# A change to a kernel

A Trainium2 kernel in raw Bass. Each change is traced through the code before it is run; then its result is given, and at the end why.

## The inputs

From the reference program:

~~~python
D_MODEL = 1024
BATCH = 1
SEQ = 1024
DEPTH = 2
CHUNK = 64
HEAD_DIM = 64
N_MIXERS = 2
SWA_Q_HEADS = 16
SWA_KV_HEADS = 4
SWA_WINDOW = 128
SWA_WIN_CHUNKS = SWA_WINDOW // CHUNK
FOX_HEADS = 16
FOX_QBLOCK = 128
D_FF = -(-8 * D_MODEL // (3 * 256)) * 256
ROPE_THETA = 10000.0
RMS_EPS = 1e-6
NEG_INF = -1e30
N_A_LAYERS = (DEPTH + 1) // 2
N_B_LAYERS = DEPTH // 2
kernel_name = "hybrid_swa_sink_fox_trunk"
_drawn_inputs = setup_inputs
def setup_inputs(seed: int = 0) -> dict:
    key = jax.random.key(seed)
    ks = jax.random.split(key, 16)
    f32 = jnp.float32
    D = D_MODEL
    swa_in_w = (SWA_Q_HEADS + 2 * SWA_KV_HEADS) * HEAD_DIM
    fox_in_w = 3 * FOX_HEADS * HEAD_DIM + FOX_HEADS
    x = jax.random.normal(ks[0], (BATCH, SEQ, D), f32)
    norm_mix = 1.0 + 0.05 * jax.random.normal(ks[1], (DEPTH, D), f32)
    norm_ffn = 1.0 + 0.05 * jax.random.normal(ks[2], (DEPTH, D), f32)
    swa_w_in = jax.random.normal(ks[3], (N_A_LAYERS, D, swa_in_w), f32) * D ** -0.5
    swa_sinks = jax.random.normal(ks[4], (N_A_LAYERS, SWA_Q_HEADS), f32)
    swa_w_out = jax.random.normal(ks[5], (N_A_LAYERS, SWA_Q_HEADS * HEAD_DIM, D), f32) * (SWA_Q_HEADS * HEAD_DIM) ** -0.5
    fox_w_in = jax.random.normal(ks[6], (N_B_LAYERS, D, fox_in_w), f32) * D ** -0.5
    fox_f_bias = (jnp.linspace(1.0, 6.0, FOX_HEADS, dtype=f32)[None, :]
                  + 0.1 * jax.random.normal(ks[7], (N_B_LAYERS, FOX_HEADS), f32))
    fox_w_out = jax.random.normal(ks[8], (N_B_LAYERS, FOX_HEADS * HEAD_DIM, D), f32) * (FOX_HEADS * HEAD_DIM) ** -0.5
    ffn_w_gate_up = jax.random.normal(ks[9], (DEPTH, D, 2 * D_FF), f32) * D ** -0.5
    ffn_w_down = jax.random.normal(ks[10], (DEPTH, D_FF, D), f32) * D_FF ** -0.5
    norm_final = 1.0 + 0.05 * jax.random.normal(ks[11], (D,), f32)
    return {"x": x, "norm_mix": norm_mix, "norm_ffn": norm_ffn,
            "swa_w_in": swa_w_in, "swa_sinks": swa_sinks, "swa_w_out": swa_w_out,
            "fox_w_in": fox_w_in, "fox_f_bias": fox_f_bias, "fox_w_out": fox_w_out,
            "ffn_w_gate_up": ffn_w_gate_up, "ffn_w_down": ffn_w_down,
            "norm_final": norm_final}
def setup_inputs(seed=0):
    import zlib
    import numpy as np
    out = dict(_drawn_inputs(seed))
    spreads = {}
    factors = {'swa_sinks': 8.0}
    for name, (base, spread) in spreads.items():
        noise = np.random.default_rng([zlib.crc32(name.encode()), seed]).standard_normal(out[name].shape)
        drawn = base * np.exp(spread * noise) if base else spread * noise
        out[name] = __import__('jax').numpy.asarray(drawn.astype(out[name].dtype))
    for name, factor in factors.items():
        out[name] = (out[name] * factor).astype(out[name].dtype)
    return out
~~~

## The kernel

This version passes the check below. Parts that the changes do not touch are left out, as marked.

~~~python
import numpy as np
from contextlib import ExitStack
import concourse.bass as bass
from concourse import mybir
FP32 = mybir.dt.float32
F32R = mybir.dt.float32r
BF16 = mybir.dt.bfloat16
ALU = mybir.AluOpType
ACT = mybir.ActivationFunctionType
AX = mybir.AxisListType
P = 128
SEQ = 1024
# ... lines 13 to 15 left out
HALF = SEQ // 2
HD = 64
CHUNK = 64
# ... lines 19 to 21 left out
D_FF = 2816
FT = D_FF // P
# ... lines 24 to 26 left out
D_REST = FT - KD * DG
# ... lines 28 to 34 left out
def trunk(nc, x, norm_mix, norm_ffn, swa_w_in, swa_sinks, swa_w_out, fox_w_in, fox_f_bias, fox_w_out,
          w_gate_up, w_down, norm_final, rope, masks, out):
    ctx = ExitStack()
    with ctx:
# ... lines 39 to 51 left out
        fox_loads = [[[at(f"fox_{w}{e}_{n}", k, [P, SEQ], F32R) for w, k in zip(("q_hi", "q_lo", "k"), ks)]
                      for e, ks in enumerate(heads)] + [at(f"fox_v_{n}", kv, [P, TT, P]) if kv else None]
                     for n, heads, kv in (("even", ((60, 124, 132), (120, 128, 52)), 136),
                                          ("odd", ((64, 68, 72), (76, 80, 84)), 48),
                                          ("first", ((142, 146, 150), (158, 162, 166)), None))]
# ... lines 57 to 85 left out
        p1_keep = at("p1_keep", 84, [P, HALF])
        p5_keep = at("p5_keep", 86, [P, HALF])
# ... lines 88 to 132 left out
        eps_c = small("eps_c", [P, 1])
        warm = small("warm", [P, 1])
# ... lines 135 to 146 left out
        psum = nc.alloc_psum_tensor("psum", [P, 8 * HALF], FP32)
        bank = [psum[:, i * HALF:(i + 1) * HALF] for i in range(8)]
# ... lines 149 to 151 left out
        hid_scr = nc.dram_tensor("hid_scr", [P, FT, SEQ], FP32).ap()
# ... lines 153 to 206 left out
        prod_a = sem("prod_a")
        prod_b = sem("prod_b")
        p1_kept = sem("p1_kept")
        p5_kept = sem("p5_kept")
        p57_kept = sem("p57_kept")
        u2_kept = sem("u2_kept")
        c_done = sem("c_done")
# ... lines 214 to 236 left out
        x_stored = sem("x_stored")
        x_back = [sem(f"x_back{i}") for i in range(4)]
        out_t = sem("out_t")
        out_ready = [sem(f"out_ready{i}") for i in range(2)]
        out_stored = [sem(f"out_stored{i}") for i in range(2)]
        C_A0 = 0
        C_O0 = C_A0 + SWA_IN
        C_F0 = C_O0 + 2 * KD
        C_A1 = C_F0 + KD
        C_O1 = C_A1 + FOX_IN
        C_F1 = C_O1 + 2 * KD
        C_END = C_F1 + KD
        def wait(eng, s, value):
            if not (isinstance(value, int) and value <= 0):
                eng.wait_ge(s, value)
        NP = 7
        P_BANK = (0, 2, 1, 3, 0, 1, 3)
        S_OF = {2: 0, 3: 1, 4: 2, 5: 3}
        D_PAIRS = (3, 0, 1, 2)
        D_SET_TICK = (33, 35, 37, 45, 51, 52)
        D_W_TICK = (53, 54)
        D_CHAIN = (0, 1, 0, 1, 1, 0, 1)
        D_BEFORE = {2: 0, 3: 1, 4: 3, 5: 2, 6: 4}
        D_TO = ((0, 0), (0, 0), (1, 1), (0, 1), (1, 1), (0, 1), (1, 0))
        D_SUM = {2: 0, 3: 1, 4: 2, 5: 3}
        D_SLOT = (0, 1, 2, 3, 0, 1, 2, 3, 0, 1, 2, 3, 0, 2)
        NORM_SEQ = {(0, None): 0, (1, 0): 1, (1, 1): 2, (2, None): 3, (3, 0): 4, (3, 1): 5, (4, None): 6}
        SQ_USED = (0, 14, 30, 44, 60)
        def norm_ssq(k):
            return bank[5] if k else start_ssq
        def start_ps(t):
            return psum[:, t % 4 * D:(t % 4 + 1) * D].rearrange("p (k q) -> p k q", q=P)
        def norm_tiles(part):
            return range(TT) if part is None else range(4 * part, 4 * part + 4)
        def norm_cols(part):
# ... lines 272 to 278 stand in the diff
            if i in S_OF:
                return a_sum[S_OF[i]][:, :, :]
            strip, k0 = {0: (0, 0), 1: (0, KH), 6: (1, KH)}[i]
            return a_raw[q][:, strip, k0:k0 + KH, :]
        def d_split(c):
            return c // 28, c % 28 // 4, c % 4
        def d_bank(c):
            g, i, w = d_split(c)
            return bank[4 * D_CHAIN[i] + w]
        def d_last_use(n):
            return max((m for m in range(n) if D_SLOT[m] == D_SLOT[n]), default=None)
        def d_loads(layer, n):
            per_layer = len(range(n % 4, DSTEPS, 4))
            return 16 * (per_layer * layer + n // 4 + 1)
        def d_summed_at(layer, g, i, w):
            return 16 * (DG * layer + g) + 4 * D_SUM[i] + w + 1
        def k_half(tile, odd):
            return tile[:, :, :].rearrange("p (k t) n -> p t k n", t=2)[:, odd]
        def d_operand(g, i, w):
            if i in (2, 3, 5):
                return a_sum[w][:, :, :]
            if i == 4:
                return d_diff[w % 2][:, :, :]
            return k_half(d_odd[g][w] if i == 6 else d_even[w], 0 if i == 1 else 1)
        def out_bank(t):
            b = (0, 2, 6)[t % 3]
            return psum[:, b * HALF:b * HALF + D]
        def half(h):
            return slice(h * HALF, (h + 1) * HALF)
        def apart(eng):
            eng.nop(nofuse=True)
        block = ctx.enter_context(nc.Block())
        class Attention:
            def __init__(self, name):
                self.name, self.fox = name, name == "fox"
# ... lines 314 to 380 left out
        def a_done(a, pi, i, first):
            if i == 0:
                return None if first else (pi - 1 if a.fox else 2 * pi - 1, 1, a.steps - 1)
# ... lines 384 to 415 left out
        def fox_operands(u, b):
            return fox_loads[2 if isinstance(u, int) and u == 0 else b]
        def fox_v_of(b):
            return fox_loads[b][2]
        def fox_cum(u, e):
            return cum_all[2 if isinstance(u, int) and u == 0 and e == 0 else e]
# ... lines 422 to 430 left out
        def _(sp):
            def load_w(c, p, src, n=KD, into=w_raw):
                wait(sp, w_split, c - 1)
# ... lines 434 to 444 left out
            def load_heads(a, u, b):
                wait(sp, a.max_done, 2 * a.steps * (u - 1))
# ... lines 447 to 455 left out
            def load_cum(a, u):
                for e in range(2):
                    wait(sp, a.max_done, a.count(u - 1, e, a.steps - 1) + 1)
                    sp.dma_start(fox_cum(u, e)[:, :], cum_scr[bass.ds(2 * u + e, 1), :].to_broadcast([P, SEQ]))\
                        .then_inc(cum_in[e], 16)
            def load_v(a, u, b):
                wait(sp, a.pv_done, a.groups * (u - 1))
                sp.dma_start(fox_v_of(b)[:, :, :], fox_v[bass.ds(u * P, P), :, :]).then_inc(a.v_in[b], 16)
            def swap_halves(c):
                sp.wait_ge(evac_done, 2 * c + 2)
                wait(sp, c_ready, c)
# ... lines 467 to 481 left out
            def load_a(layer, j, q):
                r = FT * layer + j
                wait(sp, a_low, NP * (r - 1))
                sp.dma_start(a_raw[q][:, 0, :, :], strip(gu_view[layer], j)).then_inc(a_loaded[q], 16)
                sp.dma_start(a_raw[q][:, 1, :, :], strip(gu_view[layer], FT + j)).then_inc(a_loaded[q], 16)
            def store_hid(layer, j, q):
                sp.wait_ge(hid_done, 2 * (FT * layer + j + 1))
# ... lines 489 to 493 left out
            def load_ffn(layer, c0, stored_x):
# ... lines 495 to 503 left out
                load_a(layer, FT - 2, 0)
                store_hid(layer, FT - 5, 1)
                load_a(layer, FT - 1, 1)
                store_hid(layer, FT - 4, 0)
                store_hid(layer, FT - 3, 1)
                load_down(layer, c0, stored_x)
            def load_down(layer, c0, stored_x):
                last, base = FT * layer + FT - 1, DP * layer
# ... lines 512 to 519 left out
                def load_block(n):
# ... lines 521 to 527 left out
                    if (m := d_last_use(n)) is None:
                        sp.wait_ge(*prod_at(last, D_SLOT[n]))
# ... lines 530 to 534 left out
                def load_d(m):
                    load_w(c0 + m, m % 2, view[:, KD * DG:FT, m * P:(m + 1) * P], D_REST, dw_raw)
                def load_x(i):
                    sp.dma_start(x_t[:, 2 * i:2 * i + 2, :], x_scr[:, 2 * i:2 * i + 2, :]).then_inc(x_ffn[i], 16)
                sp.wait_ge(a_low, NP * last)
# ... lines 540 to 544 left out
                store_hid(layer, FT - 2, 0)
                sp.wait_ge(a_low, NP * (last + 1))
# ... lines 547 to 551 left out
                sp.wait_ge(*prod_at(last, 4))
                for w in range(4):
                    load_odd(0, w)
                store_hid(layer, FT - 1, 1)
                load_x(0)
                for q in range(2):
                    sp.wait_ge(hid_stored[q], 16 * (FT // 2 * (layer + 1)))
                load_x(1)
                sp.wait_ge(*prod_at(last, 6))
# ... lines 561 to 680 left out
        def _(pool):
# ... lines 682 to 709 left out
            def weight_sums(r, q):
# ... lines 711 to 713 left out
                for n, (dst, in0, in1, op) in enumerate(((0, a10, a11, ALU.add), (1, a00, a10, ALU.subtract),
                                                         (2, a_sum[0][:, :, :], a00, ALU.subtract),
                                                         (3, a01, a_sum[2][:, :, :], ALU.subtract))):
                    wait(pool, a_low, NP * (r - 1) + 3 + n)
                    wait(pool, a_summed, 4 * r + n)
                    nc.gpsimd.tensor_tensor(a_sum[dst][:, :, :], in0, in1, op).then_inc(a_summed, 1)
            def ffn_sums(layer):
                weight_sums(FT * layer + 1, 1)
                with pool.Fori(1, FT // 2) as i:
                    for q in range(2):
                        weight_sums(FT * layer + 2 * i + q, q)
            def down_sums(layer):
                base, last = DP * layer, FT * layer + FT - 1
                pool.wait_ge(a_low, NP * (last + 1))
                for g in range(DG):
                    for i in (2, 3, 4, 5):
                        for w in range(4):
# ... lines 731 to 738 left out
                            elif i == 3:
                                pool.wait_ge(d_alow, before + 4 * 2 + 1)
                                dst, in0, in1, op = a_sum[w][:, :, :], a_sum[w][:, :, :], k_half(even, 0), ALU.subtract
                            elif i == 4:
                                if w >= 2:
                                    pool.wait_ge(d_alow, before + 4 * 4 - 1)
                                elif g:
                                    pool.wait_ge(d_alow, before - 28 + 4 * 4 + 3)
                                else:
                                    pool.wait_ge(c_done, 4 * (last + 1))
# ... lines 749 to 755 left out
            def sum_squares_out(g):
                used = SQ_USED[g]
                for j in range(2 * KD):
# ... lines 759 to 762 left out
                    wait(pool, sq_used, used)
# ... lines 764 to 769 left out
            def sum_squares(g):
                def pair(i, first):
                    for p in range(2):
                        for h in range(2):
# ... lines 774 to 776 left out
                            if first and p == 0:
# ... lines 778 to 784 left out
            def rope_cosine(c):
                pool.wait_ge(evac_done, 2 * c + 2)
                wait(pool, c_ready, c)
# ... lines 788 to 806 left out
            weight_sums(FT, 0)
# ... lines 808 to 812 left out
        def _(act):
            def high(c, p):
                if isinstance(c, int) and c < SWA_IN:
# ... lines 816 to 818 left out
                wait(act, mm_done, 2 * c - 2)
                nc.scalar.activation(w_hi[p][:, :, :], w_raw[p][:, :, :], ACT.Copy).then_inc(w_high, 1)
            def d_high(c, p, n=D_REST):
                act.wait_ge(w_loaded[p], 8 * (c - p) + 16)
                wait(act, mm_done, 2 * c - 2)
                nc.scalar.activation(dw_hi[p][:, 0:n, :], dw_raw[p][:, 0:n, :], ACT.Copy).then_inc(w_high, 1)
            def norm_root(k, part=None):
# ... lines 826 to 830 left out
                nc.scalar.activation(nat_y[:, c], norm_ssq(k)[:, c], ACT.Sqrt, bias=eps_c[:, :], scale=1.0 / D)\
                    .then_inc(sd_done, 1)
            def norm_spread(k, part=None):
                rstd = rstd_ffn if k % 2 else rstd_lin
                for h in range(2) if part is None else (part,):
                    act.wait_ge(bc_done, 2 * k + h + 1)
                    nc.scalar.activation(rstd[:, half(h)], bank[6 + h], ACT.Copy).then_inc(rstd_ready, 1)
            def part_high_of(p, before, scale, s, value):
                act.wait_ge(s, value)
                wait(act, stored[p], 16 * (before - p))
                nc.scalar.activation(part_hi[p][:, :], work_c[:, :], ACT.Copy, scale=scale).then_inc(part_high, 1)
            def value_copy(p, n, into, before=None):
                if before is not None:
                    act.wait_ge(stored[p], before)
                for h in range(2):
                    act.wait_ge(part_t, 2 * n + h + 1)
                    nc.scalar.activation(into[p][:, half(h)], bank[4 + h], ACT.Copy).then_inc(value_high, 1)
# ... lines 848 to 851 left out
            def values_high(g):
                act.wait_ge(wv_in[g], 16)
                nc.scalar.activation(wv_hi[g][:, :, :], wv_raw[g][:, :, :], ACT.Copy).then_inc(wv_high, 1)
            def value_tile(n):
                g, t = n // TT, n % TT
                act.wait_ge(value_mm, n + 1)
                nc.scalar.activation(value_out[n % 4][:, :], bank[4 + n % 4], ACT.Copy, scale=nat_y[:, t:t + 1])\
# ... lines 859 to 880 left out
            def probs_high(a, u, e, s):
# ... lines 882 to 885 left out
                wait(act, a.pv_done, a.groups * u + g - 1)
# ... lines 887 to 889 left out
                if a.fox:
                    for dst, src in fox_pieces(blocks, tb, fox_p[e][par]):
                        last = nc.scalar.activation(dst, src, ACT.Copy)
                    last.then_inc(a.p_act, 1)
                else:
                    nc.scalar.activation(swa_p[par][:, :], tb, ACT.Copy).then_inc(a.p_act, 1)
            def result_high(a, u, e, s):
                g = a.group(s)
                act.wait_ge(a.pv_done, a.groups * u + g + 1)
                if a.fox:
                    apart(act)
                    nc.scalar.activation(o_hi[g // 2][:, bass.ds(u, 1), g % 2 * 2 * P:(g % 2 + 1) * 2 * P],
                                         bank[O_BANK][:, 0:2 * P].unsqueeze(1), ACT.Copy).then_inc(a.oh_done, 1)
                else:
                    nc.scalar.activation(swa_out(o_hi, u, s), swa_result(), ACT.Copy).then_inc(a.oh_done, 1)
            def pair_act(a, pi, first, last):
                for i in range(2 * a.steps):
# ... lines 907 to 910 left out
                    if done := a_done(a, pi, i, first):
# ... lines 912 to 928 left out
            def update_out(c0, g, layer):
                k, r0 = g + 1, FT * layer
                for j in range(2 * KD):
# ... lines 932 to 937 left out
                    elif j >= 2:
# ... lines 939 to 942 left out
                    if 0 <= j - 2 < NP:
                        weight_high(r0, 0, j - 2)
# ... lines 945 to 948 left out
                    if j == KD + 4:
                        block_high(layer, 0)
                    if j == KD + 5:
                        block_high(layer, 1)
            def update_ffn(c0, k, c_next=None):
                def pair(i, ahead):
                    for p in range(2):
                        c, m = c0 + 2 * i + p, 2 * i + p
                        for h in range(2):
# ... lines 958 to 960 left out
                            nc.scalar.activation(dst, x_t[:, bass.ds(m, 1), half(h)], ACT.Copy,
# ... lines 962 to 967 left out
                        elif c_next:
# ... lines 969 to 972 left out
            def weight_high(r, q, i):
                if i in S_OF:
                    act.wait_ge(a_summed, 4 * r + i - 1)
                elif i != 1:
                    act.wait_ge(a_loaded[q], 16 * (r - q) + 32)
                wait(act, *prod_at(r - 1, i))
                nc.scalar.activation(a_hi[i][:, :, :], a_block(q, i), ACT.Copy).then_inc(a_high, 1)
            def block_high(layer, i):
                src = (n00, n10, b_full[2], b_full[3], b_full[4], n11, b_full[6])[i]
                if i < 2 or i == 5:
                    act.wait_ge(n_done, 4 * layer + (1, 2, 0, 0, 0, 4)[i])
                if i >= 2:
                    act.wait_ge(t_dve, 4 * layer + (0, 0, 1, 2, 3, 4, 4)[i])
                nc.scalar.activation(b_hi[i][:, :, :], src[:, :, :], ACT.Copy).then_inc(b_high, 1)
            def set_part_high(layer, k):
                act.wait_ge(set_in[k], 16 * (layer + 1))
                nc.scalar.activation(set_hi[k][:, :], set_full[k][:, :], ACT.Copy).then_inc(set_high, 1)
            def down_weight_high(layer, c):
                g, i, w = d_split(c)
                if c >= NP:
                    act.wait_ge(d_prod, DP * layer + c - NP + 1)
                else:
                    act.wait_ge(*prod_at(FT * layer + FT - 1, c))
                if i in D_SUM:
                    act.wait_ge(d_summed, d_summed_at(layer, g, i, w))
                elif i == 6:
                    act.wait_ge(d_odd_in[g], 64 * (layer + 1))
                else:
                    act.wait_ge(d_even_in[w], 16 * (DG * layer + g + 1))
                nc.scalar.activation(a_hi[c % NP][:, :, :], d_operand(g, i, w), ACT.Copy).then_inc(d_ahigh, 1)
            def down_block_high(layer, n):
                act.wait_ge(d_block_in[n % 4], d_loads(layer, n))
                nc.scalar.activation(b_hi[D_SLOT[n]][:, :, :], d_full[D_SLOT[n]][:, :, :], ACT.Copy).then_inc(d_bhigh, 1)
            def down_act(layer, c0):
                for c in range(DP):
                    if c % 4 == 2 and c // 4 + 2 < DSTEPS:
                        down_block_high(layer, c // 4 + 2)
                    if c + NP < DP:
                        down_weight_high(layer, c + NP)
                    if c in D_SET_TICK:
                        set_part_high(layer, D_SET_TICK.index(c))
# ... lines 1014 to 1036 stand in the diff
                    down_weight_high(layer, 2)
                act.wait_ge(*prod_at(r, 4))
                wait(act, c_done, 4 * r)
# ... lines 1040 to 1045 stand in the diff
                    down_weight_high(layer, 3)
                    down_weight_high(layer, 4)
                act.wait_ge(c_done, 4 * r + 3)
                nc.scalar.activation(gate_out[q][:, half(1)], gate_out[q][:, half(1)], ACT.Silu).then_inc(silu_done, 1)
                if not last:
                    weight_high(r + 1, 1 - q, 6)
                else:
                    down_weight_high(layer, 5)
                    down_weight_high(layer, 6)
            def ffn(layer, c0, k):
                r0 = FT * layer
                norm_root(k, 1)
# ... lines 1058 to 1072 stand in the diff
                ps, here = start_ps(t), (slice(None), slice(None), slice(t * P, (t + 1) * P))
                act.wait_ge(xin_t, t + 1)
                nc.scalar.activation(h_hi[here], ps, ACT.Copy)
                nc.scalar.activation(x_t[here], ps, ACT.Copy).then_inc(start_copy, 1)
                if t == 3:
                    high(0, 0)
            high(1, 1)
            act.wait_ge(start_copy, TT)
            act.dma_start(x_scr[:, :, :], x_t[:, :, :]).then_inc(x_stored, 16)
            norm_root(0)
            norm_spread(0)
            for c in range(SWA_IN - SWA_V):
                high(c + 2, c % 2)
            high(12, 0)
            nc.scalar.activation(warm[:, :], eps_c[:, :], ACT.Exp)
            own = [t[:, :, :].rearrange("p t d -> p (t d)") for t in swa_own]
            value_copy(0, 0, own)
            high(13, 1)
            value_copy(1, 1, own)
            act.wait_ge(x_stored, 16)
            attention(swa)
            update_out(C_O0, 0, 0)
            ffn(0, C_F0, 1)
            update_ffn(C_F0, 1, C_A1)
            norm_root(2)
            norm_spread(2)
            act.wait_ge(gate_in, 32)
            nc.scalar.activation(wf_hi, wf_raw[:, :, :], ACT.Copy).then_inc(gate_w, 1)
            def fox_in_pair(i, scale, first=False):
                for p in range(2):
                    m = 2 * i + p
                    c = C_A1 + m
                    high(c + 2, p)
                    if not (first and p == 0):
                        store_part(1 - p, m - 1, fox_qk, m - 1)
# ... lines 1108 to 1120 left out
            nc.scalar.activation(warm[:, :], eps_c[:, :], ACT.Exp)
# ... lines 1122 to 1132 left out
            for t in range(1, TT, 2):
                act.wait_ge(out_t, t + 1)
                nc.scalar.activation(out_tile[t][:, :], out_bank(t), ACT.Copy, scale=nat_y[:, t:t + 1])\
# ... lines 1136 to 1139 left out
        def _(dve):
# ... lines 1141 to 1225 left out
            def probs_copy(a, u, e, s):
                g = a.group(s)
                if a.fox and s:
                    wait(dve, a.pv_done, a.groups * u + g - 1)
# ... lines 1230 to 1233 left out
                if not a.fox and s % 2:
                    wait(dve, a.pv_done, a.groups * u + g - 1)
# ... lines 1236 to 1247 left out
            def pair_dve(a, pi, first, last):
                for i in range(2 * a.steps):
# ... lines 1250 to 1257 left out
                    if done := a_done(a, pi, i, first):
# ... lines 1259 to 1279 left out
            def update_out(c0, layer, back, k):
                for j in range(2 * KD):
# ... lines 1282 to 1290 left out
                    if 0 <= j - 2 < NP:
                        weight_low(FT * layer, 0, j - 2)
# ... lines 1293 to 1312 left out
                    if m < KD - 2 or c_next:
                        d_low(c0 + m + 2, m % 2, D_REST if m < KD - 2 else KD)
                    if c_next and m:
                        low_part(m - 1)
                if c_next:
                    low_part(KD - 1)
            def weight_low(r, q, i):
                dve.wait_ge(a_high, NP * r + i + 1)
                V.tensor_tensor(a_lo[i][:, :, :], a_block(q, i), a_hi[i][:, :, :].bitcast(FP32), ALU.subtract)\
                    .then_inc(a_low, 1)
            def block_low(layer, i, src):
                dve.wait_ge(b_high, NP * layer + i + 1)
                V.tensor_tensor(b_lo[i][:, :, :], src[:, :, :], b_hi[i][:, :, :].bitcast(FP32), ALU.subtract)\
                    .then_inc(b_low, 1)
            def normed(layer, k, dst, kh, h):
                for j in range(KH):
                    m = KH * kh + j
                    last = V.scalar_tensor_tensor(out=dst[:, j, :], in0=x_t[:, m, half(h)],
                                                  scalar=gains[:, k, m:m + 1], in1=rstd_ffn[:, half(h)],
                                                  op0=ALU.mult, op1=ALU.mult)
                last.then_inc(n_done, 1)
            def blocks_dve(layer, k):
                n0, t0 = 4 * layer, 4 * layer
                def mixed(dst, in0, in1):
                    V.tensor_tensor(dst[:, :, :], in0[:, :, :], in1[:, :, :], ALU.subtract).then_inc(t_dve, 1)
                dve.wait_ge(rstd_ready, 2 * k + 2)
                normed(layer, k, n01, 0, 1)
                dve.wait_ge(n_done, n0 + 3)
                mixed(b_full[2], n01, n00)
                dve.wait_ge(t_dve, t0 + 1)
                normed(layer, k, n11, 1, 1)
                block_low(layer, 2, b_full[2])
                dve.wait_ge(n_done, n0 + 4)
                mixed(b_full[3], n11, n01)
                mixed(b_full[4], n11, b_full[2])
# ... lines 1348 to 1354 stand in the diff
                dve.wait_ge(set_high, D_REST * layer + k + 1)
                V.tensor_tensor(set_lo[k][:, :], set_full[k][:, :], set_hi[k][:, :].bitcast(FP32), ALU.subtract)\
                    .then_inc(set_low, 1)
            def hidden_mixed(layer, r, i):
                n, (even, odd) = 4 * (KH * DG * layer + i), hid_out
                dve.wait_ge(hid_done, 2 * (r + 1))
                wait(dve, t_stored, 16 * (KH * DG * layer + i))
                V.tensor_tensor(t_out[:, 0, :], even[:, half(1)], even[:, half(0)], ALU.subtract).then_inc(t_made, 1)
                V.tensor_tensor(t_out[:, 1, :], odd[:, half(1)], even[:, half(1)], ALU.subtract).then_inc(t_made, 1)
                dve.wait_ge(t_made, n + 1)
                V.tensor_tensor(t_out[:, 2, :], odd[:, half(1)], t_out[:, 0, :], ALU.subtract).then_inc(t_made, 1)
                dve.wait_ge(t_made, n + 3)
                V.tensor_tensor(t_out[:, 3, :], odd[:, half(0)], t_out[:, 2, :], ALU.subtract).then_inc(t_made, 1)
                dve.wait_ge(t_made, n + 4)
            def down_weight_low(layer, c):
                g, i, w = d_split(c)
                dve.wait_ge(d_ahigh, DP * layer + c + 1)
                V.tensor_tensor(a_lo[c % NP][:, :, :], d_operand(g, i, w), a_hi[c % NP][:, :, :].bitcast(FP32), ALU.subtract)\
                    .then_inc(d_alow, 1)
            def down_block_low(layer, n):
                at0 = D_SLOT[n]
                dve.wait_ge(d_bhigh, DSTEPS * layer + n + 1)
                V.tensor_tensor(b_lo[at0][:, :, :], d_full[at0][:, :, :], b_hi[at0][:, :, :].bitcast(FP32), ALU.subtract)\
                    .then_inc(d_blow, 1)
            def down_dve(layer, c0):
                base = DP * layer
                for c in range(DP):
                    g, i, w = d_split(c)
                    row, h = D_TO[i]
                    m = 2 * D_PAIRS[w] + row
                    if c < 4:
                        dve.wait_ge(x_ffn[D_PAIRS[w]], 16 * (layer + 1))
                    dve.wait_ge(d_prod, base + c + 1)
                    wait(dve, d_add, base + c - 3)
                    V.tensor_tensor(x_t[:, m, half(h)], d_bank(c), x_t[:, m, half(h)], ALU.add).then_inc(d_add, 1)
                    if c % 4 == 2 and c // 4 + 2 < DSTEPS:
                        down_block_low(layer, c // 4 + 2)
                    if c + NP < DP:
                        down_weight_low(layer, c + NP)
                    if c in D_SET_TICK:
                        set_part_low(layer, D_SET_TICK.index(c))
                    if c in D_W_TICK:
                        d_low(c0 + D_W_TICK.index(c), D_W_TICK.index(c))
            def products_dve(r, j, q, first=False, last=False, layer=0, c0=0):
                bk = lambda i: prod_bank(q, i)
                gate_h = [gate_out[q][:, half(h)] for h in range(2)]
                hid_h = [hid_out[q][:, half(h)] for h in range(2)]
                if not last and not first:
                    weight_low(r + 1, 1 - q, 0)
                dve.wait_ge(*prod_at(r, 1))
                dve.wait_ge(p1_kept, r + 1)
                wait(dve, hid_done, 2 * (r - 1))
                V.tensor_tensor(gate_h[0], bk(1), p1_keep[:, :], ALU.add).then_inc(c_done, 1)
# ... lines 1408 to 1421 stand in the diff
                    down_weight_low(layer, 2)
                dve.wait_ge(u2_kept, r + 1)
                dve.wait_ge(p57_kept, r + 1)
                wait(dve, hid_stored[q], 8 * (r - q))
                V.tensor_tensor(hid_h[1], u2_keep[:, :], p57_keep[:, :], ALU.add).then_inc(c_done, 1)
                if not last:
                    weight_low(r + 1, 1 - q, 4)
                else:
                    down_block_low(layer, 1)
                    down_weight_low(layer, 3)
                dve.wait_ge(*prod_at(r, 5))
                V.tensor_tensor(gate_h[1], bk(5), u2_keep[:, :], ALU.add).then_inc(c_done, 1)
                if not last:
                    weight_low(r + 1, 1 - q, 5)
                else:
                    down_weight_low(layer, 4)
                dve.wait_ge(silu_done, 2 * r + 2)
                dve.wait_ge(c_done, 4 * r + 3)
                V.tensor_tensor(hid_h[1], hid_h[1], gate_h[1], ALU.mult).then_inc(hid_done, 1)
                if last:
                    down_weight_low(layer, 5)
                dve.wait_ge(*prod_at(r, 6))
                V.tensor_tensor(hid_h[0], bk(6), u2_keep[:, :], ALU.add).then_inc(c_done, 1)
                if not last:
                    weight_low(r + 1, 1 - q, 6)
                dve.wait_ge(c_done, 4 * r + 4)
                V.tensor_tensor(hid_h[0], hid_h[0], gate_h[0], ALU.mult).then_inc(hid_done, 1)
                if last:
                    down_weight_low(layer, 6)
            def ffn(layer, c0, k, stored_x):
                r0 = FT * layer
                norm_diag(k, 1)
                for i in range(2):
                    weight_low(r0 + 1, 1, i)
                blocks_dve(layer, k)
                dve.wait_ge(x_stored, stored_x)
                products_dve(r0, 0, 0, True)
                products_dve(r0 + 1, 1, 1)
                hidden_mixed(layer, r0 + 1, 0)
                with dve.Fori(1, KH * DG) as i:
                    for q in range(2):
                        products_dve(r0 + 2 * i + q, 2 * i + q, q)
                    hidden_mixed(layer, r0 + 2 * i + 1, i)
                with dve.Fori(KH * DG, FT // 2 - 1) as i:
                    for q in range(2):
                        products_dve(r0 + 2 * i + q, 2 * i + q, q)
                products_dve(r0 + FT - 2, FT - 2, 0)
                products_dve(r0 + FT - 1, FT - 1, 1, False, True, layer, c0)
                down_dve(layer, c0)
            V.memset(eps_c[:, :], EPS)
            for t in range(TT):
# ... lines 1473 to 1475 left out
                wait(dve, start_sum, t)
# ... lines 1477 to 1510 left out
            for p in range(SWA_V):
                c = SWA_IN - SWA_V + p
                wait(dve, value_high, 2 * p)
# ... lines 1514 to 1530 left out
            def fox_in_strip(m, p, scale=-1.0):
                wait(dve, part_low, m)
# ... lines 1533 to 1586 left out
        def _(pe):
            T = nc.tensor
            def columns(m, k, h):
                return m[k][:, half(h)] if isinstance(m, list) else m[:, k, half(h)]
            def chunk(c, p, n, mh, ml, ready=None, after=None, w=(w_hi, w_lo)):
                whi, wlo = w[0][p], w[1][p]
                pe.wait_ge(w_split, c + 1)
                for h in range(2):
                    wait(pe, evac_done, 2 * c + h - 3)
# ... lines 1596 to 1634 left out
            def values_t(c, free):
                pe.wait_ge(evac_done, 2 * c + 2)
                for h in range(2):
                    wait(pe, *free)
# ... lines 1639 to 1642 left out
            def value_chunks(c0, pairs, freed, early=()):
                def pair(i, first):
                    for p in range(2):
                        c = c0 + 2 * i + p
                        n = 2 * i + p
                        def after(h):
                            if h == 0 and not (first and p == 0):
# ... lines 1650 to 1661 left out
            def linear_rest(c0, pairs, n, mh, ml, first=1, w=(w_hi, w_lo)):
                with pe.Fori(first, pairs) as i:
# ... lines 1664 to 1669 left out
            def qk(a, u, e, s, b=0):
                n = a.count(u, e, s)
                at0 = e * SEQ
                wait(pe, a.max_done if a.fox else a.exp_done, n - (1 if a.fox else 3))
# ... lines 1674 to 1692 left out
                else:
                    for b in range(4):
                        c = 2 * s + b // 2
                        first = (c - 1) * CHUNK if c % 2 else c * CHUNK
                        runs = [(0, first, 2 * CHUNK)] if c % 2 else \
                            [(0, first, CHUNK)] + ([(CHUNK, first - CHUNK, CHUNK)] if c else [])
# ... lines 1699 to 1707 left out
            def transposes(a, u, e, s):
# ... lines 1709 to 1711 left out
                for j, blocks in enumerate(a.blocks[s]):
                    tb, ago = a.bank_of(e, s, j)
                    if a.fox:
                        wait(pe, *fox_copied(u, a.local(e, s) + j - ago))
                    else:
                        wait(pe, *swa_copied(n - ago))
# ... lines 1718 to 1725 left out
            def pv(a, u, e, s, b=0):
# ... lines 1727 to 1734 left out
                wait(pe, a.o_free, a.groups * u + g)
# ... lines 1736 to 1770 left out
            def pair_pe(a, pi, first, last, b=0):
                for i in range(2 * a.steps):
# ... lines 1773 to 1778 left out
                    if done := a_done(a, pi, i, first):
# ... lines 1780 to 1811 left out
                        last = T.matmul(bank[j % 4], w_lo[p][:, i, :], o_hi[h][:, i, :], start=False, stop=i == KD - 1)
                    last.then_inc(mm_done, 2)
                    if j == KD:
                        norm_sums(k, 0)
                    if j == KD + 2:
                        norm_bc(k, 0)
            def product(r, q, i, blocks=None):
                pe.wait_ge(a_low, NP * r + i + 1)
                if blocks is not None:
                    pe.wait_ge(b_low, blocks + i + 1)
                if i == 4:
                    pe.wait_ge(p1_kept, r + 1)
                if i == 5:
                    pe.wait_ge(p5_kept, r + 1)
                if i == 6:
                    pe.wait_ge(p57_kept, r + 1)
                out_ps, more = prod_bank(q, i), i >= 4
                for j in range(KH):
                    T.matmul(out_ps, a_hi[i][:, j, :], b_hi[i][:, j, :], start=not more and j == 0, stop=False,
                             skip_group_check=True)
                    T.matmul(out_ps, a_hi[i][:, j, :], b_lo[i][:, j, :], start=False, stop=False,
                             skip_group_check=True)
                    last = T.matmul(out_ps, a_lo[i][:, j, :], b_hi[i][:, j, :], start=False, stop=j == KH - 1,
                                    skip_group_check=True)
                last.then_inc(prod_at(r, i)[0], 1)
            def products(r, q):
                wait(pe, c_done, 4 * (r - 1))
                for i in range(NP):
                    product(r, q, i)
            def ffn(layer, c0, k):
                r0, b0 = FT * layer, NP * layer
                pe.wait_ge(evac_done, 2 * (c0 - 1))
                product(r0, 0, 0, b0)
                norm_sums(k, 1)
                product(r0, 0, 1, b0)
# ... lines 1847 to 1856 stand in the diff
                down_products(layer)
                def set_wait(h, k):
                    pe.wait_ge(set_low, D_REST * layer + k + 1)
                pe.wait_ge(d_add, DP * layer + 52)
                chunk(c0, 0, D_REST, set_hi, set_lo, set_wait, w=(dw_hi, dw_lo))
                chunk(c0 + 1, 1, D_REST, set_hi, set_lo, w=(dw_hi, dw_lo))
                linear_rest(c0, KD // 2, D_REST, set_hi, set_lo, w=(dw_hi, dw_lo))
            def down_products(layer):
                base, last = DP * layer, FT * layer + FT - 1
                for c in range(DP):
                    g, i, w = d_split(c)
                    n = 7 * g + i
                    if w == 0:
                        pe.wait_ge(d_blow, DSTEPS * layer + n + 1)
                    pe.wait_ge(d_alow, base + c + 1)
                    if i in D_BEFORE:
                        pe.wait_ge(d_add, base + 28 * g + 4 * D_BEFORE[i] + w + 1)
                    elif g:
                        pe.wait_ge(d_add, base + 28 * (g - 1) + 4 * (5 + i) + w + 1)
                    elif w == 0:
                        pe.wait_ge(c_done, 4 * (last + i))
                    at0, begin = D_SLOT[n], i < 3
                    for j in range(KH):
                        T.matmul(d_bank(c), a_hi[c % NP][:, j, :], b_hi[at0][:, j, :], start=begin and j == 0, stop=False,
                                 skip_group_check=True)
                        T.matmul(d_bank(c), a_hi[c % NP][:, j, :], b_lo[at0][:, j, :], start=False, stop=False,
                                 skip_group_check=True)
                        p_last = T.matmul(d_bank(c), a_lo[c % NP][:, j, :], b_hi[at0][:, j, :], start=False, stop=j == KH - 1,
                                          skip_group_check=True)
                    p_last.then_inc(d_prod, 1)
            pe.wait_ge(ident_in, 16)
            pe.wait_ge(ones_ready, 1)
            for t in range(TT):
                pe.wait_ge(xin_loaded[t], 16)
                if t >= 4:
# ... lines 1892 to 1916 left out
            for n in range(2 * TT):
# ... lines 1918 to 1921 left out
                wait(pe, value_out_done, n - 3)
# ... lines 1923 to 1973 left out
~~~

## The check

Each version is built for the chip and then run in the instruction-level simulator with its race detector on. The run must end, and the outputs must be finite and agree with the reference within bounds. A version can fail by a data race, a semaphore race, a deadlock, NaN or inf, wrong values, a read of memory that it has not written, or a refusal by the build. The simulator fills memory that was never written with NaN and refuses most reads of bytes that still belong to an earlier tile. The race detector takes semaphore waits and drains, with what follows from them, as order. Queue order serves between TensorE's matmuls and transposes, except in the row-tile case below; on another engine it does not order a compute instruction's write after an earlier compute instruction's read, whatever the distance. It also counts as data races, when nothing orders them, two engines on one PSUM bank and 32-partition quadrant, reads included; two matmuls from different row tiles of one tiling mode into one bank and quadrant; and two Pool instructions in which different Q7 cores both read or both write the same 16 partitions, the cores being counted from each operand's start partition. A wait on an engine's compute instruction covers its earlier compute instructions. Most reads of SBUF or PSUM bytes last written under another tensor's name are refused, padding included.

## Change 1, to the kernel above

~~~diff
--- before.py
+++ after.py
@@ -272,7 +272,11 @@
             t = norm_tiles(part)
             return slice(t[0], t[-1] + 1)
         def prod_at(r, i):
-            return (prod_a, 2 * r + i + 1) if i < 2 else (prod_b, 5 * r + i - 1)
+            if i < 2:
+                return prod_a, 2 * r + i + 1
+            if isinstance(r, int) and r >= 0 and r % FT < 2:
+                return prod_b, 5 * (r - r % FT) + ((1, 2, 4, 6, 8), (3, 5, 7, 9, 10))[r % FT][i - 2]
+            return prod_b, 5 * r + i - 1
         def prod_bank(q, i):
             return bank[4 * q + P_BANK[i]]
         def a_block(q, i):
@@ -1014,23 +1018,29 @@
                     if c in D_W_TICK:
                         act.wait_ge(d_prod, DP * layer + 4 * 13)
                         d_high(c0 + D_W_TICK.index(c), D_W_TICK.index(c))
-            def products_act(r, q, first=False, last=False, layer=0, c0=0):
-                bk = lambda i: prod_bank(q, i)
+            def keep_first(r, q):
                 act.wait_ge(*prod_at(r, 0))
                 wait(act, c_done, 4 * r - 3)
-                nc.scalar.activation(p1_keep[:, :], bk(0), ACT.Copy).then_inc(p1_kept, 1)
+                nc.scalar.activation(p1_keep[:, :], prod_bank(q, 0), ACT.Copy).then_inc(p1_kept, 1)
+            def keep_third(r, q):
+                act.wait_ge(*prod_at(r, 2))
+                wait(act, p57_kept, r)
+                nc.scalar.activation(p5_keep[:, :], prod_bank(q, 2), ACT.Copy).then_inc(p5_kept, 1)
+            def products_act(r, q, kept=False, first=False, last=False, layer=0, c0=0):
+                bk = lambda i: prod_bank(q, i)
+                if not first and not kept:
+                    keep_first(r, q)
                 if not last and not first:
                     weight_high(r + 1, 1 - q, 0)
                     weight_high(r + 1, 1 - q, 1)
                 act.wait_ge(c_done, 4 * r + 1)
                 nc.scalar.activation(gate_out[q][:, half(0)], gate_out[q][:, half(0)], ACT.Silu).then_inc(silu_done, 1)
-                act.wait_ge(*prod_at(r, 2))
-                wait(act, p57_kept, r)
-                nc.scalar.activation(p5_keep[:, :], bk(2), ACT.Copy).then_inc(p5_kept, 1)
-                if not last:
+                if not first and not kept:
+                    keep_third(r, q)
+                if not last and not first:
                     weight_high(r + 1, 1 - q, 2)
                     weight_high(r + 1, 1 - q, 3)
-                else:
+                elif last:
                     down_weight_high(layer, 0)
                     down_block_high(layer, 0)
                     down_weight_high(layer, 1)
@@ -1040,6 +1050,9 @@
                 nc.scalar.activation(u2_keep[:, :], bk(4), ACT.Copy).then_inc(u2_kept, 1)
                 if not last:
                     weight_high(r + 1, 1 - q, 4)
+                    if first:
+                        keep_first(r + 1, 1 - q)
+                        keep_third(r + 1, 1 - q)
                     weight_high(r + 1, 1 - q, 5)
                 else:
                     down_block_high(layer, 1)
@@ -1058,15 +1071,23 @@
                 for i in range(2):
                     weight_high(r0 + 1, 1, i)
                 norm_spread(k, 1)
-                for i in range(2, NP):
+                for i in (2, 3):
                     block_high(layer, i)
-                products_act(r0, 0, True)
-                products_act(r0 + 1, 1)
+                keep_first(r0, 0)
+                block_high(layer, 4)
+                nc.scalar.activation(warm[:, :], eps_c[:, :], ACT.Silu)
+                weight_high(r0 + 1, 1, 2)
+                keep_third(r0, 0)
+                block_high(layer, 5)
+                weight_high(r0 + 1, 1, 3)
+                block_high(layer, 6)
+                products_act(r0, 0, False, True)
+                products_act(r0 + 1, 1, True)
                 with act.Fori(1, FT // 2 - 1) as i:
                     for q in range(2):
                         products_act(r0 + 2 * i + q, q)
                 products_act(r0 + FT - 2, 0)
-                products_act(r0 + FT - 1, 1, False, True, layer, c0)
+                products_act(r0 + FT - 1, 1, False, False, True, layer, c0)
                 down_act(layer, c0)
             act.dma_start(gains[:, 0:1, :], norm_mix[0:1].rearrange("a (k p) -> p a k", p=P), allow_slow_non_contiguous=True).then_inc(gain_in, 16)
             for t in range(TT):
@@ -1348,7 +1369,9 @@
                 block_low(layer, 3, b_full[3])
                 dve.wait_ge(t_dve, t0 + 3)
                 mixed(b_full[6], n10, b_full[4])
+                weight_low(FT * layer + 1, 1, 2)
                 block_low(layer, 4, b_full[4])
+                weight_low(FT * layer + 1, 1, 3)
                 block_low(layer, 5, n11)
                 block_low(layer, 6, b_full[6])
             def set_part_low(layer, k):
@@ -1408,14 +1431,14 @@
                 if not last:
                     if not first:
                         weight_low(r + 1, 1 - q, 1)
-                    weight_low(r + 1, 1 - q, 2)
+                        weight_low(r + 1, 1 - q, 2)
                 dve.wait_ge(*prod_at(r, 3))
                 dve.wait_ge(p5_kept, r + 1)
                 wait(dve, c_done, 4 * r - 2)
                 V.tensor_tensor(p57_keep[:, :], bk(3), p5_keep[:, :], ALU.add).then_inc(p57_kept, 1)
-                if not last:
+                if not last and not first:
                     weight_low(r + 1, 1 - q, 3)
-                else:
+                elif last:
                     down_weight_low(layer, 0)
                     down_block_low(layer, 0)
                     down_weight_low(layer, 1)
@@ -1847,10 +1870,11 @@
                 norm_bc(k, 1)
                 for i in range(2):
                     product(r0 + 1, 1, i)
-                for i in range(2, NP):
+                product(r0, 0, 2, b0)
+                for i in range(3, NP):
                     product(r0, 0, i, b0)
-                for i in range(2, NP):
-                    product(r0 + 1, 1, i)
+                    product(r0 + 1, 1, i - 1)
+                product(r0 + 1, 1, NP - 1)
                 with pe.Fori(1, FT // 2) as i:
                     for q in range(2):
                         products(r0 + 2 * i + q, q)
~~~

### Trace

1. The diff, hunk by hunk.
- `prod_at`: new `prod_b` targets for integer `r` with `r % FT < 2`.
- `products_act`: the copies move into `keep_first` (`p1_keep`, `p1_kept`) and `keep_third` (`p5_keep`, `p5_kept`). A `kept` parameter is added, and the first call skips both copies and weights 2 and 3.
- After `weight_high(r + 1, 1 - q, 4)`, the first call copies for r0+1.
- ACT `ffn`: copies for r0, a `warm` Silu and weights 2 and 3 of r0+1 are placed among `block_high(4..6)`.
- `blocks_dve`: `weight_low` 2 and 3 of r0+1 are added; `products_dve` drops them when first.
- PE `ffn`: products of r0 and r0+1 alternate over banks 0, 1, 3, 4, 5, 7.

2. Do the targets match PE order? After the first products the new order is (r0,2), (r0,3), (r0+1,2), (r0,4), (r0+1,3), (r0,5), (r0+1,4), (r0,6), (r0+1,5), (r0+1,6). As `prod_b` counts above 5·r0, r0 gets 1, 2, 4, 6, 8 and r0+1 gets 3, 5, 7, 9, 10. Both tuples match. `prod_a` order stays r0: 1, 2 and r0+1: 3, 4. For r = r0+2 the general formula gives 10+1 = 11, which continues the count. Layer 1 has r0 = 22 and base 110, the total after r = 21. `weight_high(0, ...)` asks for r = -1, which `r >= 0` sends to the old formula, and that nonpositive target is skipped. r = 20, 21, 42 and 43 have remainder 20 or 21 and stay general. Only PE increments these semaphores.

3. Are arguments and counters kept in order? The last call passes `False, False, True, layer, c0`, so kept and first are false and last is true. Middle calls take both keeps. `elif last` preserves the down branch. For r0+1, `a_high` is raised for i = 0, 1, 2, 3 in `ffn`, then 4, 5, 6 in `products_act(r0)`. `a_low` follows 0, 1, then 2, 3 in `blocks_dve`, then 4, 5, 6. `b_high` and `b_low` remain 2 to 6. No block is made twice or omitted.

4. Can the block phase deadlock? DVE reaches the new `weight_low(..., 2)` after `block_low` 2 and 3 and after `mixed(b_full[6])`. It needs ACT's `weight_high(..., 2)`. ACT's preceding `block_high(4)` needs `t_dve` 3, already raised. ACT then needs `prod_at(r0,2)`; PE needs `b_low` b0+3, raised by `block_low(2)`. Earlier PE products of r0+1 need only lows 0 and 1, issued before `blocks_dve`. This closes.
DVE's `weight_low(..., 3)` follows `block_low(4)`. ACT passes `keep_third` (`p57_kept >= r0`, from the previous layer), `block_high(5)` (`t_dve` 4, n_done 4) and `prod_at(r0,3)`, which needs `b_low` b0+4 from `block_low(3)`. This closes. `block_low(6)` then gets `b_high` from ACT's last `block_high`.
Pool's r0+1 sums wait on r0 lows, which `update_out` finishes for j-2 below 7, so `a_summed` does not wait on this phase.

5. Can the rest of the first pair deadlock?
- DVE gate half 0: `prod_at(r0,1)` and `p1_kept` r0+1 are both early. It raises `c_done` 4r0+1. Then p57 needs product (r0,3) and `p5_kept` r0+1, both independent of ACT's later work.
- ACT: Silu, then product (r0,4). PE passes (r0+1,2) with low 2, then (r0,4) with `p1_kept` r0+1. ACT copies u2, writes weight 4, then `keep_first(r0+1)` waits for `c_done` 4r0+1, already due. `keep_third(r0+1)` needs product count 3 and `p57_kept` r0+1, already reachable.
- PE: (r0+1,3) has low 3, and (r0,5) has `p5_kept` r0+1. ACT weight 5 needs count 6. PE (r0+1,4) needs low 4 and `p1_kept` r0+2; DVE makes low 4 after hid half 1, which needs `u2_kept` and `p57_kept` (on layer 1 also `hid_stored[0]` from the previous layer). (r0,6) follows, giving count 8 for weight 6.
- (r0+1,5) needs low 5, made after gate half 1 from count 6, and `p5_kept` r0+2. ACT's `c_done` 4r0+3 is that same gate add.
- (r0+1,6) needs `p57_kept` r0+2. DVE's next call first needs weight 0 of r0+2, whose load is released by `a_low` NP*(r0+1) and whose ACT wait is `prod_a`. The second call then needs product count 5, already executed.
No cycle is left.

6. Are the keep buffers overwritten too early? `keep_first(r0+1)` replaces `p1_keep` after `c_done` 4r0+1, which is the DVE read. `keep_third(r0+1)` replaces `p5_keep` after `p57_kept` r0+1, also its read. Before r0 = 22, waits at 4·22-3 = 85 and 22 cover r = 21. `products_act(r0+1, 1, True)` skips duplicates, so both counters rise once per r.

7. Do PSUM accesses collide? i = 0, 1, 2, 3 use banks 0, 2, 1, 3; 4, 5, 6 reuse 0, 1, 3 with `start=False`. Each reuse waits for `p1_kept`, `p5_kept` or `p57_kept` at r+1, including r0+1 on banks 4, 5, 7. Interleaving changes no group within a bank: r0 and r0+1 have disjoint banks, so the `first_mm` clearing that the Trainium skill's PSUM page scopes to one bank and quadrant cannot cross between them.
Bank 5 also held `norm_ssq`. The new earlier (r0+1,2) still waits for low 2, behind `rstd_ready`, hence after `norm_root`. Bank 7's `norm_spread` read is likewise before `weight_high(...,3)` on ACT and is covered by the low wait. Bank 2 and 6 reuse in the loop remains behind `c_done >= 4 * (r - 1)` and the gate adds.

8. Are operands a_hi, a_lo and a_sum safe? `weight_high(r0+1,1,2)` waits for product (r0,2), and weight 3 for (r0,3). The lows follow those highs. In the alternate order (r0+1,i-1) runs after (r0,i-1), so its b block is ready. Pool overwrites `a_sum[0]` for r0+2 after `a_low` NP*(r0+1)+3, the moved low's exact completion. Its own reads are covered by `a_summed` 4(r0+2).

9. Does the Silu warm-up race? It reads `eps_c`, long ready, and writes one column never consumed by the printed lines. Older writes of `warm` are separated by cross-engine wait chains. Silu is already used on ACT, and the operands are both SBUF `[P, 1]`.

10. Does moving the keeps expose an address alias? `p1_keep` and `p5_keep` overlay the odd FoX key at 84, whose PE reads precede `prod_at(r0,0)`. Whether an n or b_full block also lies there is in left-out placement lines. The gate add on DVE loses little order: `block_low(6)` already waited for every ACT block read, and the a_high wait for weight 3 covers DVE through `t_dve` 4.

11. The riskiest new access is `keep_third(r0+1)` overwriting `p5_keep` early; `wait(act, p57_kept, r)` closes it. Counts, banks and waits agree on both layers. Hidden placement of the n and b_full blocks, which may lie on the keep buffers, is the remaining doubt. The forecast is a pass.

Verdict before the run: it passes the check (chance of passing: 87 in 100).

### Result

The version passed the check. It also gave the right result on a Trainium2 chip.

## Why change 1 passed

A near version failed with a data race:

~~~text
PsumBankConflict: PSUM bank conflict (core 0): Activation READ(psum) and the earlier PE WRITE(psum) both use PSUM bank 0, partitions 0-31, and nothing orders them: the earlier instruction is PE instruction #1788 and engine Activation is only synchronized with PE instructions through #1776.
Prior Instruction I-10002 :  PE Matmult out=[dt.float32@psum_set:[[4096, 128], [1, 512]]] in=[dt.float32r@b_hi4_181_set+1536:[[2048, 128], [1, 512]], dt.float32r@a_lo4_168_set+384:[[512, 128], [1, 128]]] start_tensor_calc=False stop_tensor_calc=True tile_size=(128, 128) tile_position=(0, 0)  update:S[prod_b]++1
[cut]
~~~

From that version to this one (the hunks that bear on the fault; 3 others are left out):

~~~diff
--- before.py
+++ after.py
@@ -273,5 +273,9 @@
             return slice(t[0], t[-1] + 1)
         def prod_at(r, i):
-            return (prod_a, 2 * r + i + 1) if i < 2 else (prod_b, 5 * r + i - 1)
+            if i < 2:
+                return prod_a, 2 * r + i + 1
+            if isinstance(r, int) and r >= 0 and r % FT < 2:
+                return prod_b, 5 * (r - r % FT) + ((1, 2, 4, 6, 8), (3, 5, 7, 9, 10))[r % FT][i - 2]
+            return prod_b, 5 * r + i - 1
         def prod_bank(q, i):
             return bank[4 * q + P_BANK[i]]
@@ -1047,4 +1051,7 @@
                 if not last:
                     weight_high(r + 1, 1 - q, 4)
+                    if first:
+                        keep_first(r + 1, 1 - q)
+                        keep_third(r + 1, 1 - q)
                     weight_high(r + 1, 1 - q, 5)
                 else:
~~~

The easiest break was the new PE order. After the first two products of each row, `prod_b` rises for (r0,2), (r0,3), (r0+1,2), (r0,4), (r0+1,3), (r0,5), (r0+1,4), (r0,6), (r0+1,5), (r0+1,6). The old formula `5 * r + i - 1` gives 5·r0+3 for (r0,4), which (r0+1,2) already meets.

The near version had that formula. The message shows it: the Activation read is of bank 0, the earlier PE write uses `b_hi4` and `a_lo4`, which is product 4 on `P_BANK[4]` = 0 with q = 0. Activation is synchronized only through #1776 and the write is #1788, 12 matmuls later, exactly one product of three matmuls for each of four j. The reader is likely the `u2_keep` copy, since that copy reads bank 0 after waiting for (r0,4); the message names only `psum` for the read and not its destination.

The table `((1, 2, 4, 6, 8), (3, 5, 7, 9, 10))` puts that wait at 5·r0+4. From r0+2 on the general formula counts from 11 again.

With true counts, `weight_high(r + 1, 1 - q, 6)` waits for count 8, behind (r0+1,4), which waits for `p1_kept` r0+2. The copy under `if first:` comes before that wait; without it the two would wait for each other (not run). The rule that a counting wait must name the increment in actual issue order comes from the code; the bank and quadrant rule from the message and the Trainium skill's PSUM page.

The trace in hindsight. The forecast was right. Step 2 decided it: it listed the ten `prod_b` increments in PE order and matched both tuples, and checked r0+2, layer 1 and r = -1. Step 5 closed the circular waits, with the early copies of r0+1 placed before weight 6. Step 10 rested on left-out placement lines, and step 9 on unshown order for older writes of `warm`. The pass settles both for the checker: no alias or race was reported. Step 11 named the `p5_keep` overwrite as the riskiest access, while the near version's failure lay in the counts that step 2 had recounted.

To carry over. When products that share one counting semaphore are reordered, list the increments in the new issue order and recompute every wait target, the first one after the reordered stretch included. Then check that each copy a later product waits for comes before any wait on a count behind that product.
